# Two hybrid layers: gated delta rule, windowed attention, feed-forward, three gated branches

A Trainium2 kernel in Tile, and a series of changes to it. Each change is traced through the code, then its result is given.

The kernel normalises 1024 tokens, projects them through weights split into a high and a low F32R part, and runs a bidirectional gated delta rule over eight chunks beside windowed attention. A feed-forward block follows, and then a second layer with three gated branches, one of them an attention whose TensorE work is interleaved by hand with other projections. TensorE accumulates in PSUM, ScalarE and VectorE evacuate it and, with GpSimd, combine in SBUF, and DMAs carry intermediate results through DRAM scratch tensors. Pools with tags and a fixed number of slots hold the tiles. The framework derives semaphore waits from the recorded accesses to tiles and scratch tensors, and a tile waits for a slot of its tag until an earlier holder's last access is over.

## The inputs

The reference program's inputs, by name, type and shape:

~~~text
x: float32 [1, 1024, 1024]
norm_mix_w: float32 [1, 1024]
w_in: float32 [1, 1024, 2832]
rel_bias: float32 [32, 8]
attn_sink: float32 [1, 8]
conv_w: float32 [1, 5, 1536]
gdn_a_log: float32 [1, 2, 4]
gdn_dt_bias: float32 [1, 2, 4]
gdn_norm_w: float32 [1, 128]
w_out: float32 [1, 1024, 1024]
norm_ffn_w: float32 [1, 1024]
w_ffn_in: float32 [1, 1024, 4096]
w_ffn_out: float32 [1, 4096, 1024]
norm_final_w: float32 [1024]
pre_norm_g_2: float32 [1, 1024]
w_in_2: float32 [1, 1024, 8192]
pool_w_2: float32 [1, 4, 128, 128]
pool_scale_2: float32 [1, 512]
conv_w_2: float32 [1, 3, 512]
conv_b_2: float32 [1, 512]
w_branch_2: float32 [1, 3, 512, 1024]
w_out_2: float32 [1, 1024, 1024]
post_norm_g_2: float32 [1, 1024]
~~~

## The kernel

This version passes the check below. Parts that the changes do not touch are left out, as marked.

~~~python
from contextlib import ExitStack
import numpy as np
import concourse.bass as bass
import concourse.tile as tile
from concourse import mybir
from concourse._compat import with_exitstack
F32 = mybir.dt.float32
F32R = mybir.dt.float32r
AF = mybir.ActivationFunctionType
ALU = mybir.AluOpType
AX = mybir.AxisListType
PSUM = bass.MemoryType.PSUM
DRAM = bass.MemoryType.DRAM
P = 128
T = 1024
NEG = -1e30
EPS = 1e-6
_BACK = [0, 1, 2, 3, 4, 5, 6, 7, 8, 8, 8, 8] + [9] * 4 + [10] * 7 + [11] * 9 + [12] * 14 + [13] * 18 + [14] * 27 + [15] * 38
def _bucket(rel):
    return _BACK[abs(rel)] + (16 if rel > 0 else 0)
def _constants():
    i = np.arange(P)
# ... lines 23 to 43 left out
def tile_hybrid_layers(ctx, tc, a, out):
# ... lines 45 to 48 left out
    def pool(c, name, bufs=1, **k):
        k.setdefault("reuse_waits", "tile")
        return c.enter_context(tc.tile_pool(name=name, bufs=bufs, **k))
# ... lines 52 to 59 left out
    def scratch(name, shape):
        return dr.tile(shape, F32, name=name, tag=name)
    def tmp(tag="t", bufs=3):
        return tp.tile([P, 512], F32, name=tag, tag=tag, bufs=bufs)
    def f32(x):
        return x.bitcast(F32)
    ident = cp.tile([P, P], F32, name="ident")
    dma(ident, a["cst"][:, 0:P])
    cc = cp.tile([P, 4], F32, name="cc")
# ... lines 69 to 73 left out
    junk = cp.tile([P, 512], F32, name="junk")
    def split(H, L, src, eng=None):
        act.copy(H, src)
        (eng or dve).tensor_sub(L, src, f32(H))
    busy = [False]
    def weight(src, n=1):
        raw = wp.tile([P, 512], F32, name="raw", tag="raw", bufs=3)
        dma(raw.rearrange("p (k m) -> p k m", k=n), src.rearrange("(k p) m -> p k m", p=P))
        H, L = (wp.tile([P, 512], F32R, name=f"w{q}", tag=f"w{q}", bufs=8) for q in "hl")
        if busy[0]:
            dve.tensor_copy(H, raw)
            gp.tensor_sub(L, raw, f32(H))
        else:
            split(H, L, raw, gp)
        return H, L
    def rows(W, k, c0):
        return weight(W[k * P : (k + 1) * P, c0 : c0 + 512])
    def cols(W, c0, n, K=8):
        g = [weight(W[k * P : (k + n) * P, c0 : c0 + 512 // n], n) for k in range(0, K, n)]
        def tile_of(k, m):
            c = (k % n) * (512 // n) + m * P
            return tuple(x[:, c : c + P] for x in g[k // n])
        return tile_of
    def dense(*args, **kw):
        for _ in dense_parts(*args, **kw):
            pass
    def dense_parts(W, c0, n, acts, epi, K=8, by_half=False):
        g = cols(W, c0, n, K)
        M = 4 // n
        for m, h in [(m, h) for h in range(2) for m in range(M)] if by_half else [(m, h) for m in range(M) for h in range(2)]:
            ps = acc512()
            for k in range(K):
                mm3(ps, g(k, m), acts[k][h], k == 0, k == K - 1)
                if k < K - 1:
                    yield
            epi(m, h, ps)
            yield
    def mm3(ps, A, B, first, last, asl=slice(None), bsl=slice(None)):
        pe.matmul(ps, A[0][:, asl], B[0][:, bsl], start=first, stop=False)
        pe.matmul(ps, A[0][:, asl], B[1][:, bsl], start=False, stop=False)
        pe.matmul(ps, A[1][:, asl], B[0][:, bsl], start=False, stop=last)
    def acc512():
        return pm[0].tile([P, 512], F32, name="mm", tag="mm")
    def sigmoid(s, x):
        act.activation(s, x, AF.Exp, scale=-1.0)
        dve.tensor_scalar(s, s, 1e18, 1.0, op0=ALU.min, op1=ALU.add)
        act.activation(s, s, AF.Ln)
        act.activation(s, s, AF.Exp, scale=-1.0)
    def rstd_of(halves):
        st = sm.tile([P, 8], F32, name="st", tag="st")
        for j in range(2):
            act.activation(junk, halves[j], AF.Square, accum_out=st[:, j : j + 1])
        return rstd_from(st)
    def rstd_from(sums):
        st = sm.tile([P, 8], F32, name="st2", tag="st2")
        dve.tensor_add(st[:, 2:3], sums[:, 0:1], sums[:, 1:2])
        dve.tensor_scalar(st[:, 3:4], st[:, 2:3], 1.0 / T, EPS, op0=ALU.mult, op1=ALU.add)
        gp.tensor_tensor(st[:, 4:5], st[:, 3:4], mhalf, op=ALU.pow)
        return st[:, 4:5]
    def to_units(halves, rs, i, wb, U, banks):
        cs = slice((i % 4) * P, (i % 4) * P + P)
        for j in range(2):
            xs = tmp()
            dve.scalar_tensor_tensor(xs, halves[j], rs, wb[:, 512 * j : 512 * j + 512], op0=ALU.mult, op1=ALU.mult)
            ps = banks[j]
            for q in range(4):
                pe.transpose(ps[:, q * P : q * P + P], xs[:, q * P : q * P + P], ident)
            H, L = (u[:, :, cs] for u in U[i // 4][j])
            pq = ps.rearrange("p (k t) -> p k t", k=4)
            act.copy(H, pq)
            dve.tensor_sub(L, pq, f32(H))
    def units(pl, name):
        return [[(pl.tile([P, 4, 512], F32R, name=f"{name}h", tag=name), pl.tile([P, 4, 512], F32R, name=f"{name}l", tag=name))
                 for _ in range(2)] for _ in range(2)]
    def kts(U, n=8):
        return [[tuple(u[:, k % 4, :] for u in U[h][k // 4]) for h in range(2)] for k in range(n)]
# ... lines 150 to 162 left out
    masks = mk.tile([P, 5, P], F32, name="masks")
# ... lines 164 to 166 left out
    G = {n: gates.tile([P, 2, 8, 4], F32, name=f"G{n}", tag=f"G{n}") for n in
         ("gc", "gl", "beta", "eg", "ed", "el", "br")}
    NR = gates.tile([P, 8, 4], F32, name="NR")
    R2 = gates.tile([P, 8, 4], F32, name="R2")
    SS = gates.tile([P, 8, 4], F32, name="SS")
    bc = gates.tile([P, 24], F32, name="bc")
    cw = gates.tile([P, 5, 12], F32, name="cw")
    gnw = gates.tile([P, 1], F32, name="gnw")
    pb = ctx.enter_context(ExitStack())
    pg = pool(pb, "pg", 2, space=PSUM)
    def bank():
        return pg.tile([P, 512], F32, name="g", tag="g")
    def bank2():
        return pg.tile([P, 512], F32, name="g2", tag="g2", bufs=2)
    halves = pg.tile([P, 2, 4, 64], F32, name="gi", tag="gi", bufs=1)
    by_tap = halves.rearrange("p d h c -> p (d h c)")
    def bank3():
        return pg.tile([P, 512], F32, name="g3", tag="g3", bufs=1)
    vap = pool(rb, "va")
    VA = vap.tile([P, 8, 2, 2, 64], F32R, name="VA")
    AB = vap.tile([P, 8, 16], F32, name="AB")
    sx = ctx.enter_context(ExitStack())
    xp = pool(sx, "xn", 8, side="right")
    s1 = ctx.enter_context(ExitStack())
    cvp = pool(s1, "cv", 4)
    ip = pool(s1, "inv", 1)
    up = pool(s1, "up", 2)
    def up_tile(tag, n=1, bufs=None):
        bufs = bufs or 2
        t = up.tile([P, n, 512], F32, name=tag, tag=tag, bufs=bufs)
        return t[:, 0, :] if n == 1 else t
    XU = units(xp, "xn")
    XN = kts(XU)
    wb = ip.tile([P, T], F32, name="wb", tag="U", bufs=2)
    for i in range(8):
        hx = cvp.tile([P, T + 4], F32, name="cv", tag="cv")[:, :T].rearrange("p (j c) -> p j c", j=2) if 0 < i < 5 else up_tile("e", 2)
        hv = [hx[:, j, :] for j in range(2)]
        dma(hx, a["x"][0][i * P : (i + 1) * P, :].rearrange("p (j c) -> p j c", j=2))
        if i == 0:
            dma(wb, a["norm_mix_w"][0].partition_broadcast(P))
        to_units(hv, rstd_of(hv), i, wb, XU, [bank(), bank2()])
    cur = {}
    def conv_epi(seg, dst):
        def epi(m, h, ps):
            if h == 0:
                cv = cvp.tile([P, T + 4], F32, name="cv", tag="cv")
                cur[seg, m] = cv
                gp.memset(cv[:, 0:2], 0.0)
                gp.memset(cv[:, T + 2 : T + 4], 0.0)
            cv = cur[seg, m]
            act.copy(cv[:, 2 + 512 * h : 514 + 512 * h], ps)
            if h == 0:
                return
            for hh in range(2):
                acc, s = (up_tile("tc", bufs=4) for _ in range(2))
                o = 512 * hh
                c = 4 * seg + m
                part = by_tap if seg != 1 or hh else bank3()
                if seg == 1:
                    act.activation(part, cv[:, o : o + 512], AF.Copy, scale=cw[:, 0, c : c + 1])
                else:
                    dve.tensor_scalar(part, cv[:, o : o + 512], cw[:, 0, c : c + 1], None, op0=ALU.mult)
                for t in range(1, 5):
                    dve.scalar_tensor_tensor(acc if t == 4 else part, cv[:, o + t : o + t + 512], cw[:, t, c : c + 1], part,
                                             op0=ALU.mult, op1=ALU.add)
                sigmoid(s, acc)
                gp.tensor_mul(acc, acc, s)
                put(dst[m, :, o : o + 512], acc)
        return epi
    def q_epi(m, h, ps):
        t = tmp()
        act.activation(t, ps, AF.Copy, scale=0.125)
        put(qa_d[m * P : (m + 1) * P, h * 512 : (h + 1) * 512], t)
    def k_epi(m, h, ps):
        t = up_tile("tq")
        act.copy(t, ps)
        put(ka_d[:, h * 512 : (h + 1) * 512], t)
    def kv_epi(m, h, ps):
        if m == 0:
            return k_epi(m, h, ps)
        t = up_tile("tq")
        act.copy(t, ps)
        pt = bank()
# ... lines 250 to 252 left out
        H, L = (VA[:, 4 * h : 4 * h + 4, :, s, :] for s in range(2))
# ... lines 254 to 256 left out
    def ab_epi(m, h, ps):
        t = up_tile("tq")
        act.copy(t[:32], ps[:32])
        pt = bank()
        for q in range(4):
            pe.transpose(pt[:, q * 32 : q * 32 + 32], t[:32, q * P : q * P + P], ident[:32, :32])
        ab = pt[:, :P].rearrange("p (i s c) -> p i s c", i=4, s=2)
        act.copy(AB[:, 4 * h : 4 * h + 4, :], ab[:, :, 0])
        dve.tensor_add(AB[:, 4 * h : 4 * h + 4, :], AB[:, 4 * h : 4 * h + 4, :], ab[:, :, 1])
    raw = wp.tile([P, 512], F32, name="raw", tag="raw", bufs=3)
    dma(raw[:, 0:P].rearrange("p (k m) -> p k m", k=8), W1[:, 2816:2832].rearrange("(k p) m -> p k m", p=P))
    WAB = wp.tile([P, 512], F32R, name="wh", tag="wh", bufs=8)[:, 0 : 2 * P].rearrange("p (k s m) -> p k s m", k=8, s=2)
    split(WAB[:, :, 0], WAB[:, :, 1], raw[:, 0:P].rearrange("p (k m) -> p k m", k=8), gp)
    cr = tmp()
    dma(cr[:60, 0:P], a["conv_w"][0].rearrange("t (j p) -> (t j) p", p=P))
# ... lines 272 to 276 left out
    dma(bc[:, 8:16], a["gdn_a_log"][0].rearrange("d h -> (d h)").partition_broadcast(P))
    dma(bc[:, 16:24], a["attn_sink"][0].partition_broadcast(P))
    dma(gnw, a["gdn_norm_w"].rearrange("o p -> p o"))
    for h in range(2):
        ps = acc512()
        for k in range(8):
            for n in range(2):
                pe.matmul(ps[:32], WAB[:, k].rearrange("p s m -> p (s m)"), XN[k][h][n], start=k + n == 0, stop=k + n == 8)
        ab_epi(0, h, ps)
    def project(c0, epi):
        for j in range(2):
            dense(W1, c0 + 256 * j, 2, XN, lambda m, h, ps, j=j: epi(2 * j + m, h, ps))
    A8 = AB[:, :, 0:8].rearrange("p c (d h) -> p d c h", d=2)
    B8 = AB[:, :, 8:16].rearrange("p c (d h) -> p d c h", d=2)
    def b24(c):
        return bc[:, c : c + 8].rearrange("p (d o h) -> p d o h", d=2, o=1).to_broadcast([P, 2, 8, 4])
# ... lines 293 to 296 left out
    act.activation(w2, w2, AF.Exp, scale=-1.0)
    act.activation(w2, w2, AF.Ln, bias=one)
    dve.scalar_tensor_tensor(w1, w1, 0.0, w2, op0=ALU.max, op1=ALU.add)
    act.activation(bc[:, 8:16], bc[:, 8:16], AF.Exp)
    for d in range(2):
        dve.scalar_tensor_tensor(w1[:, d], w1[:, d], -1.0, b24(8)[:, d], op0=ALU.mult, op1=ALU.mult)
        dve.tensor_copy(w2[:, d], B8[:, d])
    sigmoid(G["beta"], w2)
# ... lines 305 to 316 left out
    pe.transpose(ps[:64, :P], flat["gc"], ident)
    t = up_tile("kt")
    dve.tensor_copy(t[:64, :P], ps[:64, :P])
    put(gc_d, t[:64, :P])
    act.activation(t[:64, P : 2 * P], t[:64, :P], AF.Exp)
    put(eg_d, t[:64, P : 2 * P])
    dve.tensor_scalar(flat["eg"], flat["eg"], -1.0, None, op0=ALU.mult)
    def chunk_of(src, c, tag):
        t = up_tile(tag)
        dma(t.rearrange("p (h c) -> p h c", h=4), src[:, :, c * P : (c + 1) * P].rearrange("h p c -> p h c"))
        return t
    def hs(h):
        return slice(h * P, (h + 1) * P)
    def by_head(x):
        return x.rearrange("p (h c) -> p h c", h=4)
    project(1280, conv_epi(1, gk_d))
    for c in range(8):
        e = up_tile("e", 2)
        g4 = gc_d.rearrange("(d c h) t -> c d (h t)", d=2, c=8)[c]
        dma(e, g4.partition_broadcast(P))
        for d in range(2):
            for h in range(4):
                dve.scalar_tensor_tensor(e[:, d, hs(h)], e[:, d, hs(h)], G["gc"][:, d, c, h : h + 1], neg[d],
                                         op0=ALU.subtract, op1=ALU.min)
            act.activation(e[:, d], e[:, d], AF.Exp)
        put(e_d[c].rearrange("d i j -> i d j"), e)
    z4 = ip.tile([P, P], F32, name="z4")
    dve.tensor_scalar(z4, G["beta"][:, 0, 0, 0:1].to_broadcast([P, P]), 0.0, None, op0=ALU.mult)
    for d in range(2):
        dma(xbq_d[0][d].rearrange("c h i j -> i (c h) j"), z4.unsqueeze(1).to_broadcast([P, 32, P]))
    for c in range(8):
        kT = chunk_of(gk_d, c, "kT")
        ps = bank()
        for h in range(4):
            pe.transpose(ps[:, hs(h)], kT[:, hs(h)], ident)
        kt = up_tile("kt")
        act.copy(kt, ps)
        put(kv_d[c, 0], kt)
        for h in range(4):
            act.activation(junk[:, 0:P], kt[:, hs(h)], AF.Square, accum_out=SS[:, c, h : h + 1])
        dve.tensor_scalar(SS[:, c], SS[:, c], EPS, None, op0=ALU.add)
        dve.reciprocal(R2[:, c], SS[:, c])
        gp.tensor_tensor(NR[:, c], SS[:, c], phalf.to_broadcast([P, 4]), op=ALU.pow)
        for d in range(2):
            dve.tensor_mul(G["br"][:, d, c], G["beta"][:, d, c], R2[:, c])
        kk = bank2()
        for h in range(4):
            pe.matmul(kk[:, hs(h)], kT[:, hs(h)], kT[:, hs(h)], start=True, stop=True)
        e = up_tile("e", 2)
        dma(e, e_d[c].rearrange("d i j -> i d j"))
        b = up_tile("b", 2)
        for d in range(2):
            for h in range(4):
                dve.scalar_tensor_tensor(b[:, d, hs(h)], kk[:, hs(h)], G["br"][:, d, c, h : h + 1], e[:, d, hs(h)],
                                         op0=ALU.mult, op1=ALU.mult)
            put(xbq_d[1][d][c].rearrange("h i j -> i h j"), by_head(b[:, d]))
    for d in range(2):
        U = ip.tile([P, 32, 32], F32, name="U", tag="U", bufs=2)
        X = ip.tile([P, 32, 32], F32, name="X", tag="X", bufs=2)
        M = ip.tile([P, 31, 31], F32, name="M", tag="M", bufs=2)
        for b in range(4):
            r = slice(32 * b, 32 * b + 32)
            dma(U[r], xbq_d[1][d].rearrange("c h i j -> (c h) i j")[:, r, r])
        dve.tensor_scalar(U, U, -1.0, None, op0=ALU.mult)
        gp.memset(X, 0.0)
        gp.memset(X.rearrange("p i j -> p (i j)")[:, 0:1024:33], 1.0)
        for s in range(1, 32):
            i = 31 - s if d == 0 else s
            r = slice(i + 1, 32) if d == 0 else slice(0, i)
            m = M.rearrange("p a b -> p (a b)")[:, : s * s].rearrange("p (a b) -> p a b", a=s)
            dve.tensor_tensor(m, U[:, i, r].unsqueeze(1).to_broadcast([P, s, s]),
# ... lines 388 to 401 left out
    dve.tensor_add(ml[:8], ps[:8, :], ml[:8])
    put(line_d, ml[:8])
    dma(wide_d, line_d.unsqueeze(1).to_broadcast([8, P, 512]))
    def z_epi(m, h, ps):
        t = tmp()
        act.copy(t, ps)
        put(zs_d[m * P : (m + 1) * P, h * 512 : (h + 1) * 512], t)
    PV, PQ, PZ, PA = (1792, conv_epi(2, gv_d)), (768, conv_epi(0, gq_d)), (2304, z_epi), (0, q_epi)
    project(*PV)
    for c in (0, 7, 1, 6, 2, 5, 3, 4):
        vT = chunk_of(gv_d, c, "kT")
        ps = bank3()
        for h in range(4):
            pe.transpose(ps[:, hs(h)], vT[:, hs(h)], ident)
        t = up_tile("kt")
        for h in range(4):
            act.activation(t[:, hs(h)], ps[:, hs(h)], AF.Copy, scale=NR[:, c, h : h + 1])
        put(kv_d[c, 1], t)
    project(*PQ)
    for c in (0, 7, 1, 6, 2, 5, 3, 4):
        kT, qT = chunk_of(gk_d, c, "kT"), chunk_of(gq_d, c, "qT")
        ps = bank2()
        for h in range(4):
            pe.matmul(ps[:, hs(h)], kT[:, hs(h)], qT[:, hs(h)], start=True, stop=True)
        e = up_tile("e", 2)
        dma(e, e_d[c].rearrange("d i j -> i d j"))
        for d in range(2):
            for h in range(4):
                dve.scalar_tensor_tensor(e[:, d, hs(h)], ps[:, hs(h)], G["br"][:, d, c, h : h + 1], e[:, d, hs(h)],
                                         op0=ALU.mult, op1=ALU.mult)
            put(xbq_d[2][d][c].rearrange("h i j -> i h j"), by_head(e[:, d]))
    s1.close()
    s2 = ctx.enter_context(ExitStack())
    xb = pool(s2, "xb", 3)
# ... lines 436 to 439 left out
    def ldt(tag="l1", bufs=None):
        return ld.tile([P, 512], F32, name=tag, tag=tag, bufs=bufs)
    def utt():
        return ut.tile([P, 512], F32, name="ut", tag="ut")
    def scaled(eng, o, x, g):
        eng.tensor_tensor(o.rearrange("p (h c) -> p h c", h=4), x.rearrange("p (h c) -> p h c", h=4),
                          g.unsqueeze(2).to_broadcast([P, 4, P]), op=ALU.mult)
    state = [None, None]
    OC = {}
    def chunk(step, d):
        return step if d == 0 else 7 - step
    inv = {}
    def invert(step, d):
        c = chunk(step, d)
        Xt, Bt = (xb.tile([P, 512], F32, name=n, tag=n, bufs=b) for n, b in (("X", XB), ("B", 3)))
        for n, t in enumerate((Xt, Bt)):
            dma(by_head(t), xbq_d[n][d][c].rearrange("h i j -> i h j"))
        X, B = by_head(Xt), by_head(Bt)
        Tt = by_head(utt())
        dve.transpose(Tt, X)
        a, b = d, 1 - d
        def blocks(x, n, q):
            return x.rearrange("p h (r q c) -> p h r q c", q=2, c=n)[:, :, :, q]
        ps = halves[:, d]
        for h in range(4):
            pe.matmul(ps[:, h], B[:, h], blocks(Tt, 32, a)[:, h], start=True, stop=True)
        Qs = by_head(utt())
        gp.memset(blocks(Qs, 32, b), 0.0)
        act.copy(blocks(Qs, 32, a), ps.rearrange("p h (r c) -> p h r c", r=2))
        yield
        p2 = halves[:, d]
        for h in range(4):
            pe.matmul(p2[:, h], Qs[:, h], blocks(X, 32, b)[:, h], start=True, stop=True)
        for n in range(2):
            r = slice(64 * n + 32 * a, 64 * n + 32 * a + 32)
# ... lines 475 to 481 left out
        for h in range(4):
            pe.matmul(ps[:, h], B[:, h], Tt[:, h, ra], start=True, stop=True)
        Qs = by_head(utt())
        gp.memset(Qs[:, :, rb], 0.0)
        act.copy(Qs[:, :, ra], ps)
        yield
        p2 = halves[:, d]
        for h in range(4):
            pe.matmul(p2[:, h], Qs[:, h], X[:, h, rb], start=True, stop=True)
        dve.tensor_sub(X[ra, :, rb], X[ra, :, rb], p2[ra])
        inv[step, d] = X
    def advance(step, d):
        c = chunk(step, d)
        X = inv.pop((step, d))
        KQt = ldt("KQ", KV)
        KQ = by_head(KQt)
        dma(KQ, xbq_d[2][d][c].rearrange("h i j -> i h j"))
        kv = ld.tile([P, 2, 512], F32, name="kv", tag="kv", bufs=KV)
        dma(kv, kv_d[c].rearrange("n i j -> i n j"))
        k, v = kv[:, 0, :], kv[:, 1, :]
        S = state[d]
        if step < 7:
            dve.tensor_mul(G["ed"][:, d, c], G["ed"][:, d, c], G["br"][:, d, c])
            scaled(gp, k, k, G["ed"][:, d, c])
        if S is not None:
            kT, gr, qT = (ldt(n, KV) for n in ("kT", "gr", "qT"))
            dma(by_head(kT), gk_d[:, :, c * P : (c + 1) * P].rearrange("h p c -> p h c"))
            dma(gr, eg_d.rearrange("(d c h) t -> d c (h t)", d=2, c=8)[d, c].partition_broadcast(P))
            dma(by_head(qT), gq_d[:, :, c * P : (c + 1) * P].rearrange("h p c -> p h c"))
            gp.tensor_mul(qT, qT, gr)
            yield
            ps = bank2()
            for h in range(4):
                pe.matmul(ps[:, hs(h)], kT[:, hs(h)], S[:, hs(h)], start=True, stop=True)
            for h in range(4):
                dve.scalar_tensor_tensor(v[:, hs(h)], ps[:, hs(h)], G["eg"][:, d, c, h : h + 1], v[:, hs(h)],
                                         op0=ALU.mult, op1=ALU.add)
        yield
        ps = bank2()
        for h in range(4):
            pe.matmul(ps[:, hs(h)], X[:, h], v[:, hs(h)], start=True, stop=True)
# ... lines 523 to 525 left out
        if step < 7:
# ... lines 527 to 529 left out
            S2 = stp.tile([P, 512], F32, name="S", tag="S")
# ... lines 531 to 539 left out
        for h in range(4):
            if S is not None:
                pe.matmul(ps[:, hs(h)], S[:, hs(h)], qT[:, hs(h)], start=True, stop=False)
            pe.matmul(ps[:, hs(h)], vr[:, hs(h)], KQ[:, h], start=S is None, stop=True)
        if c not in OC:
            OC[c] = op.tile([P, 512], F32, name="oc", tag="oc")
            act.copy(OC[c], ps)
        else:
            dve.tensor_add(OC[c], OC[c], ps)
    def both(stage, step):
        runs = [stage(step, d) for d in range(2)]
        while runs:
            runs = [r for r in runs if next(r, True) is None]
    XB, KV, LOOK = 6, 2, 2
    for t in range(8 + LOOK):
        if t >= LOOK:
            both(advance, t - LOOK)
        if t < 8:
            both(invert, t)
    project(*PA)
    project(*PZ)
    sx.close()
    s3 = ctx.enter_context(ExitStack())
    ap_ = pool(s3, "attn", side="right")
    for kv in range(2):
        bias = ap_.tile([P, 4, 384], F32, name="bias", tag="bias")
        w = wide_d[4 * kv : 4 * kv + 4]
        dma(bias, bass.AP(w.tensor, w.offset + 127, [[511, P], [P * 512, 4], [1, 384]]))
        KH, KL = (ap_.tile([P, T], F32R, name="KH", tag="KH", bufs=2) for _ in range(2))
        KR = ap_.tile([P, 4, 384], F32, name="KR", tag="S", bufs=3).rearrange("p a b -> p (a b)")[:, :T]
        for s in range(2):
            dma(KR[64 * s : 64 * s + 64], ka_d[kv * 64 : kv * 64 + 64, :])
        split(KH, KL, KR, gp)
        for n in range(8):
            j0, j1 = (P if n == 0 else 0), (256 if n == 7 else 384)
            nk = j1 - j0
            t0 = (n - 1) * P + j0
            R = ap_.tile([P, 512], F32, name="R", tag="R", bufs=1)
            src = qa_d[kv * 256 : (kv + 1) * 256, n * P : (n + 1) * P].rearrange("(h d) t -> d h t", d=64)
            for s in range(2):
                dma(R[64 * s : 64 * s + 64].rearrange("p (h t) -> p h t", h=4), src)
            Q = ap_.tile([P, 512], F32R, name="Q", tag="Q", bufs=2)
            act.copy(Q, R)
            gp.tensor_sub(Q[64:], R[64:], f32(Q[64:]))
            st = sm.tile([P, 24], F32, name="sa", tag="sa")
            S = ap_.tile([P, 4, 384], F32, name="S", tag="S", bufs=3)
            for h in range(4):
                ps = acc512()
                pe.matmul(ps[:, :nk], Q[:, hs(h)], KH[:, t0 : t0 + nk], start=True, stop=False)
                pe.matmul(ps[:, :nk], Q[:, hs(h)], KL[:, t0 : t0 + nk], start=False, stop=True)
                dve.tensor_tensor_reduce(S[:, h, :nk], ps[:, :nk], bias[:, h, j0:j1], 1.0, NEG, ALU.add, ALU.max,
                                         st[:, h : h + 1])
            snk = bc[:, 16 + 4 * kv : 20 + 4 * kv]
            dve.tensor_tensor(st[:, 4:8], st[:, 0:4], snk, op=ALU.max)
            dve.tensor_scalar(st[:, 8:12], st[:, 4:8], -1.0, None, op0=ALU.mult)
            dve.tensor_add(st[:, 12:16], snk, st[:, 8:12])
            act.activation(st[:, 12:16], st[:, 12:16], AF.Exp)
            for h in range(4):
                act.activation(S[:, h, :nk], S[:, h, :nk], AF.Exp, bias=st[:, 8 + h : 9 + h],
                               accum_out=st[:, 16 + h : 17 + h])
            dve.tensor_add(st[:, 16:20], st[:, 16:20], st[:, 12:16])
# ... lines 601 to 608 left out
            for b in range(nb):
# ... lines 610 to 612 left out
                H, L = (ap_.tile([P, 512], F32R, name="PT", tag="PT", bufs=4) for _ in range(2))
# ... lines 614 to 629 left out
    WO = a["w_out"][0]
    Hs = {}
    for n in range(2):
        g = [rows(WO, k, 512 * n) for k in range(4)]
        for i in range(8):
            raw = gu.tile([P, 512], F32, name="ar", tag="ar", bufs=2)
            dma(raw, at_d[i].rearrange("p k q -> p (k q)"))
            u = gu.tile([P, 512], F32R, name="auh", tag="gu"), gu.tile([P, 512], F32R, name="aul", tag="gu")
# ... lines 638 to 643 left out
            Hs[i, n] = hp.tile([P, 512], F32, name="h", tag="h")
# ... lines 645 to 647 left out
    for c in order:
        o = OC[c]
        qT = gu.tile([P, 512], F32, name="l1", tag="l1")
        dma(qT.rearrange("p (h c) -> p h c", h=4), gq_d[:, :, c * P : (c + 1) * P].rearrange("h p c -> p h c"))
        zt = gu.tile([P, 512], F32, name="l1", tag="l1")
        dma(zt.rearrange("p (h c) -> p h c", h=4), zs_d[:, c * P : (c + 1) * P].rearrange("(h p) c -> p h c", h=4))
        act.activation(qT, qT, AF.Square, scale=0.128)
        zg = gu.tile([P, 512], F32, name="l1", tag="l1")
        sigmoid(zg, zt)
        gp.tensor_mul(zt, zt, zg)
        s = gu.tile([P, 512], F32, name="l1", tag="l1")
# ... lines 659 to 666 left out
        u = gu.tile([P, 512], F32R, name="guh", tag="gu"), gu.tile([P, 512], F32R, name="gul", tag="gu")
# ... lines 668 to 688 left out
    def normw(v):
        w = wbp.tile([P, 1024], F32, name="wb", tag="wb")
        dma(w, v.partition_broadcast(P))
        return w
    wb = normw(a["norm_ffn_w"][0])
    HU = units(xup, "u")
    HN = kts(HU)
    for p, i in enumerate(order):
        hv = [Hs[i, 0], Hs[i, 1]]
        to_units(hv, rstd_of(hv), p, wb, HU, [pt.tile([P, 512], F32, name="g", tag="g") for _ in range(2)])
    F1, F2 = a["w_ffn_in"][0], a["w_ffn_out"][0]
    for c in range(8):
        D = {}
        def f1_epi(m, h, ps):
            t = tmp()
            act.activation(t, ps, AF.Relu)
            act.activation(t, t, AF.Square)
            D[m, h] = tuple(hid.tile([P, 512], F32R, name="hid", tag="hid") for _ in range(2))
            split(*D[m, h], t)
# ... lines 708 to 720 left out
    wg = wbp.tile([P, 1024], F32, name="wg", tag="wg")
    dma(wg, a["pre_norm_g_2"][0].partition_broadcast(P))
    HU = units(xup, "u")
    HH = kts(HU)
    for i in order:
# ... lines 726 to 730 left out
        to_units(hv, rstd_of(hv), i, wg, HU, [pt.tile([P, 512], F32, name="g", tag="g") for _ in range(2)])
    BLOCK = [(slice(0, 96), slice(0, 96)), (slice(96, 97), slice(P - 1, P)), (slice(97, P), slice(96, P - 1))]
    g = []
    for k in range(8):
        raw = wp.tile([P, 512], F32, name="raw", tag="raw", bufs=3)
        dma(raw, W2[k * P : (k + 1) * P, 4096:4608])
        g.append(tuple(hid.tile([P, 512], F32R, name="hid", tag="hid") for _ in range(2)))
# ... lines 738 to 759 left out
    sm2 = cp2.tile([P, 2, P], F32, name="sm2")
    dma(sm2, a["cst"][:, 6 * P : 8 * P].rearrange("p (m c) -> p m c", c=P))
    upto = cp2.tile([P, P], F32R, name="upto")
    act.copy(upto, sm2[:, 0])
    neg2 = sm2[:, 1]
    cnt = cp2.tile([P, 4, 16], F32, name="cnt")
    dma(cnt, a["cst"][:, 8 * P : 8 * P + 64].rearrange("p (g c) -> p g c", c=16))
    cw2 = cp2.tile([P, 3, 4], F32, name="cw2")
    dma(cw2, a["conv_w_2"][0].rearrange("t (j p) -> p t j", p=P))
    cb2 = cp2.tile([P, 4], F32, name="cb2")
    dma(cb2, a["conv_b_2"][0].rearrange("(j p) -> p j", p=P))
    psc = cp2.tile([P, 4], F32, name="psc")
    dma(psc, a["pool_scale_2"][0].rearrange("(j p) -> p j", p=P))
    def mt(tag="mx", bufs=4):
        return mx.tile([P, 512], F32, name=tag, tag=tag, bufs=bufs)
    pwr = mt()
    dma(pwr.rearrange("p (g d) -> p g d", g=4), a["pool_w_2"][0].rearrange("g c d -> c g d"))
    PW = tuple(cp2.tile([P, 512], F32R, name=f"PW{n}") for n in "hl")
    split(*PW, pwr)
    def s_epi(dst, scale, m0):
        def epi(m, h, ps):
            t = tmp()
            if dst is sk_d:
                for to, fr in BLOCK:
                    act.copy(t.rearrange("p (b c) -> p b c", b=4)[:, :, to], ps.rearrange("p (b c) -> p b c", b=4)[:, :, fr])
            else:
                act.activation(t, ps, AF.Copy, scale=scale)
            put(dst[(m0 + m) * P : (m0 + m + 1) * P, 512 * h : 512 * h + 512], t)
        return epi
# ... lines 789 to 792 left out
    def ct(name, dt=F32, bufs=2):
        return ch.tile([P, 512], dt, name=name, tag=name, bufs=bufs)
    heads, queries = {}, {}
    def prepare(hd, half):
        r = slice(64 * hd, 64 * hd + 64)
        if hd not in heads:
            K = kq.tile([P, T], F32R, name="K", tag="K", bufs=2)
            V = kq.tile([P, 8, 2, 64], F32R, name="V", tag="V", bufs=2)
            heads[hd] = K, V
            for n in range(2):
                c = slice(512 * n, 512 * n + 512)
                R = tmp()
# ... lines 805 to 813 left out
        R = tmp()
        for s in range(2):
            dma(R[64 * s : 64 * s + 64], sq_d[r, 512 * half : 512 * half + 512])
        Q = [kq.tile([P, 512], F32R, name="Q", tag=f"Q{n}", bufs=3) for n in range(2)]
        split(*Q, R, gp)
        queries[hd, half] = Q
    def stream(hd, half):
# ... lines 821 to 824 left out
        N = len(kbs)
        cut = [slice(max(0, P * kb - 512 * half), 512) for kb in kbs]
        st = {}
        def logits(j):
            kb, cs = kbs[j], cut[j]
            l = pl.tile([P, 512], F32, name="l", tag="l")
# ... lines 831 to 844 left out
        def closing(j):
            (u, e), cs = st[j], cut[j]
            if j:
                cp = cut[j - 1]
                dve.tensor_sub(e[96:97, cp], e[96:97, cp], Sb[0][0:1, cp])
            eH, eL = ct("eh", F32R, EB), ct("el", F32R, EB)
            dve.tensor_copy(eH[:, cs], e[:, cs])
            dve.tensor_sub(eL[:, cs], e[:, cs], f32(eH[:, cs]))
            st[j] = u, (eH, eL)
        def sums(j):
            Sb[0] = pS.tile([P, 512], F32, name="S", tag="S")
            for n, x in enumerate(st[j][1]):
                pe.matmul(Sb[0][:, cut[j]], upto, x[:, cut[j]], start=n == 0, stop=n == 1)
        def weights(j):
            u, cs = st[j][0], cut[j]
            dve.tensor_add(u[:, cs], u[:, cs], Sb[0][:, cs])
            act.activation(u[:, cs], u[:, cs], AF.Exp)
            uH, uL = ct("uh", F32R), ct("ul", F32R)
            dve.tensor_copy(uH[:, cs], u[:, cs])
            gp.tensor_sub(uL[:, cs], u[:, cs], f32(uH[:, cs]))
            st[j] = st[j] + ((uH, uL),)
        def values(j):
            for x in st.pop(j)[2]:
                pe.matmul(Ob[:, cut[j]], V[:, kbs[j]].rearrange("p s d -> p (s d)"), x[:, cut[j]], start=False, stop=True,
                          skip_group_check=True)
# ... lines 870 to 873 left out
        for j in range(1, N + 1):
# ... lines 875 to 878 left out
            if j == 2:
                Ob = pO.tile([P, 512], F32, name="O", tag="O")
# ... lines 881 to 891 left out
    FILL, EB = (0, 1), 3
    turns, free = [], [0, 2]
    for hd in range(8):
        for half in (1, 0):
            n = min(range(2), key=lambda n: free[n])
            start, length = free[n], 5 + 4 * half
            run = stream(hd, half)
            turns.append((start - 1.5, n, lambda hd=hd, half=half: prepare(hd, half), True))
            for t in range(length + 1):
                turns += [(start + t, n, lambda run=run: next(run, None), k in FILL) for k in range(2)]
            free[n] += length
    turns = [t[2:] for t in sorted(turns, key=lambda x: x[:2])]
    busy[0] = True
    def gated(ps, y, dst, scale=None):
        x = mt()
        sigmoid(x, ps)
        dve.tensor_mul(x, x, ps)
        if scale is not None:
            dve.scalar_tensor_tensor(x, y, scale, x, op0=ALU.mult, op1=ALU.mult)
        elif y is not None:
            gp.tensor_mul(x, x, y)
        put(dst, x)
    AHEAD, LEAD, SPARE = 8, 24, 24
    ga_d = scratch("ga_d", [AHEAD * P, T])
    def others():
        for q in range(4):
            w, before_, pooled = 2 << q, {}, {}
            def pv_epi(m, h, ps, q=q, w=w, prev=before_, pooled=pooled):
                v = mx.tile([P, 528], F32, name="v", tag="v", bufs=2)
                if h == 0:
                    gp.memset(v[:, 0:16], 0.0)
                else:
                    gp.tensor_copy(v[:, 0:16], prev[0][:, 512:528])
                act.copy(v[:, 16:], ps)
                prev[h] = v
                s, b = v, 1
                while b < w:
                    f = 16 - (w - 2 * b)
                    n = mx.tile([P, 528], F32, name="sums", tag="sums", bufs=2)
                    gp.tensor_add(n[:, f:], s[:, f:], s[:, f - b : 528 - b])
                    s, b = n, 2 * b
                t = mt()
                dve.scalar_tensor_tensor(t, s[:, 16:], 1.0 / w, v[:, 16:], op0=ALU.mult, op1=ALU.subtract)
                if h == 0:
                    z = sm.tile([P, 16], F32, name="z16", tag="z16")
# ... lines 937 to 939 left out
            def pg_epi(m, h, ps, q=q, pooled=pooled):
                H, L = (mx.tile([P, 512], F32R, name="pool", tag=f"p{n}", bufs=1) for n in "HL")
                split(H, L, pooled[h])
                pp = acc512()
                mm3(pp, PW, (H, L), True, True, asl=hs(q))
                gated(ps, pp, y_d[0][q * P : (q + 1) * P, 512 * h : 512 * h + 512], psc[:, q : q + 1])
            yield from dense_parts(W2, q * P, 4, HH, pv_epi)
            def sg_epi(m, h, ps, q=q):
                gated(ps, None, sg_d[q * P : (q + 1) * P, 512 * h : 512 * h + 512])
            yield from dense_parts(W2, 4608 + q * P, 4, HH, sg_epi)
            yield from dense_parts(W2, 512 + q * P, 4, HH, pg_epi)
        for j in range(4):
            X, Z, Y = {}, {}, {}
            def cx_epi(m, h, ps, X=X):
                X[h] = mt()
                act.copy(X[h], ps)
            def cc_epi(m, h, ps, j=j, X=X, Z=Z, Y=Y):
                z = mx.tile([P, 528], F32, name="z", tag="v", bufs=2)
                if h == 0:
                    gp.memset(z[:, 0:16], 0.0)
                else:
                    gp.tensor_copy(z[:, 0:16], Z[0][:, 512:528])
                Z[h] = z
                dve.tensor_mul(z[:, 16:], ps, X[h])
                y = Y[h] = mt()
                dve.tensor_scalar(y, z[:, 14:526], cw2[:, 0, j : j + 1], cb2[:, j : j + 1], op0=ALU.mult, op1=ALU.add)
                for t in range(1, 3):
                    dve.scalar_tensor_tensor(y, z[:, 14 + t : 526 + t], cw2[:, t, j : j + 1], y, op0=ALU.mult, op1=ALU.add)
            def cb_epi(m, h, ps, Y=Y):
                dve.tensor_mul(Y[h], Y[h], ps)
            def cg_epi(m, h, ps, j=j, Y=Y):
                gated(ps, Y[h], y_d[1][j * P : (j + 1) * P, 512 * h : 512 * h + 512])
            for c0, epi in ((1024, cx_epi), (2048, cc_epi), (1536, cb_epi), (2560, cg_epi)):
                yield from dense_parts(W2, c0 + j * P, 4, HH, epi)
        for m in range(AHEAD):
            def ga_epi(_, h, ps, m=m):
                x = mt()
                sigmoid(x, ps)
                put(ga_d[m * P : (m + 1) * P, 512 * h : 512 * h + 512], x)
            yield from dense_parts(W2, 5120 + P * m, 4, HH, ga_epi)
    total, done, fill = 64 * (7 + 2 * AHEAD / 8), 0, others()
    with tc.manual_schedule(engines={mybir.EngineType.PE}):
        for t, turn in enumerate(turns):
            turn[0]()
            while turn[1] and done < LEAD + (t + 1) / len(turns) * (total - LEAD - SPARE):
                next(fill, None)
                done += 1
        for _ in fill:
# ... lines 988 to 994 left out
    yp = pool(s7, "y")
    gt = pool(s7, "gt")
    ac = pool(s7, "acc", 16)
    A = {}
    for n in range(3):
        Y = {}
        for h in range(2):
            for k in range(4):
                raw = gt.tile([P, 512], F32, name="yr", tag="yr", bufs=2)
                dma(raw, y_d[n][k * P : (k + 1) * P, 512 * h : 512 * h + 512])
                if n == 2:
                    raw2 = gt.tile([P, 512], F32, name="yr", tag="yr", bufs=2)
                    dma(raw2, sg_d[k * P : (k + 1) * P, 512 * h : 512 * h + 512])
                    gp.tensor_mul(raw, raw, raw2)
                Y[k, h] = tuple(yp.tile([P, 512], F32R, name="y", tag="y", bufs=20) for _ in range(2))
                split(*Y[k, h], raw)
        for m in range(8):
            ahead = n == 0 and m < AHEAD
            gw = None if ahead else cols(W2, 5120 + 1024 * n + P * m, 4)
            bw = cols(a["w_branch_2"][0][n], P * m, 4, K=4)
            for h in range(2):
                s = gt.tile([P, 512], F32, name="s", tag="s", bufs=4)
                if ahead:
                    dma(s, ga_d[m * P : (m + 1) * P, 512 * h : 512 * h + 512])
                else:
                    ps = acc512()
                    for k in range(8):
                        mm3(ps, gw(k, 0), HH[k][h], k == 0, k == 7)
                    sigmoid(s, ps)
                ps = acc512()
                for k in range(4):
                    mm3(ps, bw(k, 0), Y[k, h], k == 0, k == 3)
                if n == 0:
                    A[m, h] = ac.tile([P, 512], F32, name="a", tag="a")
                    dve.tensor_mul(A[m, h], ps, s)
                else:
                    dve.tensor_mul(s, ps, s)
                    gp.tensor_add(A[m, h], A[m, h], s)
    MU = units(xup, "u")
    MG = kts(MU)
# ... lines 1035 to 1039 left out
    wb = fo.tile([P, 1024], F32, name="wb")
    dma(wb, a["post_norm_g_2"][0].partition_broadcast(P))
    zst = fo.tile([P, 8, 2], F32, name="zst")
    Z = {}
    for n in range(2):
        g = [rows(a["w_out_2"][0], k, 512 * n) for k in range(8)]
        for i in range(8):
# ... lines 1047 to 1050 left out
            if n == 0:
                Z[i] = fo.tile([P, 512], F32, name="z", tag="z", bufs=8)
# ... lines 1053 to 1055 left out
            xr = fo.tile([P, 1024], F32, name="xr", tag="xr", bufs=4)
# ... lines 1057 to 1065 left out
_INS = ["x", "norm_mix_w", "w_in", "rel_bias", "attn_sink", "conv_w", "gdn_a_log", "gdn_dt_bias", "gdn_norm_w",
        "w_out", "norm_ffn_w", "w_ffn_in", "w_ffn_out", "norm_final_w", "pre_norm_g_2", "w_in_2", "pool_w_2",
        "pool_scale_2", "conv_w_2", "conv_b_2", "w_branch_2", "w_out_2", "post_norm_g_2"]
def kernel(**inputs):
# ... lines 1070 to 1077 left out
    for name, v in arrays.items():
        aps[name[3:]] = nc.dram_tensor(name, v.shape, mybir.dt.from_np(v.dtype), kind="ExternalInput").ap()
    out = nc.dram_tensor("out_0", (1, T, 1024), F32, kind="ExternalOutput").ap()
# ... lines 1081 to 1085 left out
~~~

## The check

Each version is built for the chip and then run in the instruction-level simulator with its race detector on. The run must end, and the outputs must be finite and agree with the reference within bounds. A version can fail by a data race (a PSUM bank conflict among them), a semaphore race, a deadlock, NaN or inf, wrong values, a read of memory that it has not written, or a refusal by the build. The simulator fills memory that was never written with NaN and refuses most reads of bytes that still belong to an earlier tile. Tile gives a tile its slot at its first write; tiles of one tag take their slots in the order in which the code first writes them, while other ready work may be reordered; a deadlock over slots is found when the kernel is built.

## Change 1, to the kernel above

~~~diff
--- before.py
+++ after.py
@@ -417,19 +417,6 @@
         for h in range(4):
             act.activation(t[:, hs(h)], ps[:, hs(h)], AF.Copy, scale=NR[:, c, h : h + 1])
         put(kv_d[c, 1], t)
-    project(*PQ)
-    for c in (0, 7, 1, 6, 2, 5, 3, 4):
-        kT, qT = chunk_of(gk_d, c, "kT"), chunk_of(gq_d, c, "qT")
-        ps = bank2()
-        for h in range(4):
-            pe.matmul(ps[:, hs(h)], kT[:, hs(h)], qT[:, hs(h)], start=True, stop=True)
-        e = up_tile("e", 2)
-        dma(e, e_d[c].rearrange("d i j -> i d j"))
-        for d in range(2):
-            for h in range(4):
-                dve.scalar_tensor_tensor(e[:, d, hs(h)], ps[:, hs(h)], G["br"][:, d, c, h : h + 1], e[:, d, hs(h)],
-                                         op0=ALU.mult, op1=ALU.mult)
-            put(xbq_d[2][d][c].rearrange("h i j -> i h j"), by_head(e[:, d]))
     s1.close()
     s2 = ctx.enter_context(ExitStack())
     xb = pool(s2, "xb", 3)
@@ -453,7 +440,7 @@
         c = chunk(step, d)
         Xt, Bt = (xb.tile([P, 512], F32, name=n, tag=n, bufs=b) for n, b in (("X", XB), ("B", 3)))
         for n, t in enumerate((Xt, Bt)):
-            dma(by_head(t), xbq_d[n][d][c].rearrange("h i j -> i h j"))
+            (dma if step else put)(by_head(t), xbq_d[n][d][c].rearrange("h i j -> i h j"))
         X, B = by_head(Xt), by_head(Bt)
         Tt = by_head(utt())
         dve.transpose(Tt, X)
@@ -495,9 +482,10 @@
         X = inv.pop((step, d))
         KQt = ldt("KQ", KV)
         KQ = by_head(KQt)
-        dma(KQ, xbq_d[2][d][c].rearrange("h i j -> i h j"))
+        first = dma if step else put
+        first(KQ, xbq_d[2][d][c].rearrange("h i j -> i h j"))
         kv = ld.tile([P, 2, 512], F32, name="kv", tag="kv", bufs=KV)
-        dma(kv, kv_d[c].rearrange("n i j -> i n j"))
+        first(kv, kv_d[c].rearrange("n i j -> i n j"))
         k, v = kv[:, 0, :], kv[:, 1, :]
         S = state[d]
         if step < 7:
~~~

The change removes `project(*PQ)` and the loop after it from before `s1.close()`, and issues the step 0 loads in `invert` and `advance` through `put` instead of `dma`. Two things are to be checked: whether everything that later code reads from `gq_d` and `xbq_d[2]` has been written, and whether the `put` loads are ordered after the writes to `xbq_d` and `kv_d`.

`PQ` still names `(768, conv_epi(0, gq_d))`, but the call `project(*PQ)`, whose epilogue puts the convolved queries into `gq_d`, is deleted. The deleted loop also held `put(xbq_d[2][d][c].rearrange("h i j -> i h j"), by_head(e[:, d]))`, which filled `xbq_d[2]`. `advance` still loads `KQ` from `xbq_d[2][d][c]` at every step. At step 0, `state` holds `None`, so the `gq_d` load under `if S is not None` is skipped, and `chunk(0, 0)` is 0. The load of `xbq_d[2][0][0]` therefore comes first, and all its four 128 by 128 blocks are still the fill of unwritten memory.

The loads through `put` are ordered: the waits come from the recorded accesses, and the Trainium skill (DMA: Bandwidth & Descriptors) makes the completion semaphore the order between DMAs, whichever queue issues them. Those of `xbq_d[1]` and `kv_d` follow their puts. For `xbq_d[2]` there is no write left to wait for.

The later `gq_d` loads, from step 1 on, are a second fault of the same kind. The `KQ` load already carries NaN.

Verdict: it produces NaN or inf.

Result: the version produced NaN or inf.

~~~text
NonfiniteError: qry0_d_98 has 65536 nan elements, 100%
~~~

## Change 2, to the kernel above

~~~diff
--- before.py
+++ after.py
@@ -198,13 +198,15 @@
     XU = units(xp, "xn")
     XN = kts(XU)
     wb = ip.tile([P, T], F32, name="wb", tag="U", bufs=2)
-    for i in range(8):
-        hx = cvp.tile([P, T + 4], F32, name="cv", tag="cv")[:, :T].rearrange("p (j c) -> p j c", j=2) if 0 < i < 5 else up_tile("e", 2)
+    def first_norm(i):
+        hx = cvp.tile([P, T + 4], F32, name="cv", tag="cv")[:, :T].rearrange("p (j c) -> p j c", j=2) if 0 < i < 4 else up_tile("e", 2)
         hv = [hx[:, j, :] for j in range(2)]
         dma(hx, a["x"][0][i * P : (i + 1) * P, :].rearrange("p (j c) -> p j c", j=2))
         if i == 0:
             dma(wb, a["norm_mix_w"][0].partition_broadcast(P))
         to_units(hv, rstd_of(hv), i, wb, XU, [bank(), bank2()])
+    for i in range(4):
+        first_norm(i)
     cur = {}
     def conv_epi(seg, dst):
         def epi(m, h, ps):
@@ -265,7 +267,7 @@
         dve.tensor_add(AB[:, 4 * h : 4 * h + 4, :], AB[:, 4 * h : 4 * h + 4, :], ab[:, :, 1])
     raw = wp.tile([P, 512], F32, name="raw", tag="raw", bufs=3)
     dma(raw[:, 0:P].rearrange("p (k m) -> p k m", k=8), W1[:, 2816:2832].rearrange("(k p) m -> p k m", p=P))
-    WAB = wp.tile([P, 512], F32R, name="wh", tag="wh", bufs=8)[:, 0 : 2 * P].rearrange("p (k s m) -> p k s m", k=8, s=2)
+    WAB = gates.tile([P, 8, 2, 16], F32R, name="WAB")
     split(WAB[:, :, 0], WAB[:, :, 1], raw[:, 0:P].rearrange("p (k m) -> p k m", k=8), gp)
     cr = tmp()
     dma(cr[:60, 0:P], a["conv_w"][0].rearrange("t (j p) -> (t j) p", p=P))
@@ -277,7 +279,19 @@
     dma(bc[:, 8:16], a["gdn_a_log"][0].rearrange("d h -> (d h)").partition_broadcast(P))
     dma(bc[:, 16:24], a["attn_sink"][0].partition_broadcast(P))
     dma(gnw, a["gdn_norm_w"].rearrange("o p -> p o"))
+    GK = [cols(W1, 1280 + 256 * j, 2) for j in range(2)]
+    k_conv = conv_epi(1, gk_d)
+    def key_part(j, m, h):
+        ps = acc512()
+        for k in range(8):
+            mm3(ps, GK[j](k, m), XN[k][h], k == 0, k == 7)
+        k_conv(2 * j + m, h, ps)
     for h in range(2):
+        if h:
+            for j in range(2):
+                for m in range(2):
+                    key_part(j, m, 0)
+                    first_norm(4 + 2 * j + m)
         ps = acc512()
         for k in range(8):
             for n in range(2):
@@ -329,8 +343,10 @@
         return slice(h * P, (h + 1) * P)
     def by_head(x):
         return x.rearrange("p (h c) -> p h c", h=4)
-    project(1280, conv_epi(1, gk_d))
-    for c in range(8):
+    for j in range(2):
+        for m in range(2):
+            key_part(j, m, 1)
+    def decay(c):
         e = up_tile("e", 2)
         g4 = gc_d.rearrange("(d c h) t -> c d (h t)", d=2, c=8)[c]
         dma(e, g4.partition_broadcast(P))
@@ -340,6 +356,8 @@
                                          op0=ALU.subtract, op1=ALU.min)
             act.activation(e[:, d], e[:, d], AF.Exp)
         put(e_d[c].rearrange("d i j -> i d j"), e)
+        return e
+    decays = {0: decay(0)}
     z4 = ip.tile([P, P], F32, name="z4")
     dve.tensor_scalar(z4, G["beta"][:, 0, 0, 0:1].to_broadcast([P, P]), 0.0, None, op0=ALU.mult)
     for d in range(2):
@@ -362,8 +380,9 @@
         kk = bank2()
         for h in range(4):
             pe.matmul(kk[:, hs(h)], kT[:, hs(h)], kT[:, hs(h)], start=True, stop=True)
-        e = up_tile("e", 2)
-        dma(e, e_d[c].rearrange("d i j -> i d j"))
+        e = decays.pop(c)
+        if c < 7:
+            decays[c + 1] = decay(c + 1)
         b = up_tile("b", 2)
         for d in range(2):
             for h in range(4):
~~~

The change interleaves the second half of the first norm with the key projection, moves `WAB` to `gates`, and hands decay tiles to the key loop in `decays`. Two things are to be checked: whether the `wh`, `wl` and `cv` slots cover the `GK` and `cv` tiles held across both halves, and whether two `e` slots suffice when `decay(c + 1)` is written before chunk `c`'s tile is last read.

`GK` makes two `cols` calls of four weights each, so it takes eight `wh` and eight `wl` tiles, and both tags have `bufs=8`. `WAB` now lies in `gates`, and the next weights are asked for after the last `key_part(j, m, 1)`. For `cv`, `first_norm` takes three tiles, i = 1 to 3, whose readers end inside `first_norm`. The four `key_part(j, m, 0)` calls then take one each and hold it until half 1. Between them `first_norm(4 + 2 * j + m)` uses tag `e`, since `0 < i < 4` is false. Four tiles meet four slots. Half 0 of `XN` comes from `first_norm(0)` to `first_norm(3)`, written before any key part.

In iteration c the tile of chunk c is live while `decay(c + 1)` fills the second slot. The next request, `decay(c + 2)`, stands in iteration c + 1, after the eight multiplies that read chunk c's tile and after its `put`. Those need `kk`, `G["br"]` and a `b` slot, never `decay(c + 2)`. Two slots suffice, and `e_d` still receives all eight chunks.

Verdict: it passes the check.

Result: the version passed the check.

## Change 3, on top of change 2

~~~diff
--- before.py
+++ after.py
@@ -380,9 +380,8 @@
         kk = bank2()
         for h in range(4):
             pe.matmul(kk[:, hs(h)], kT[:, hs(h)], kT[:, hs(h)], start=True, stop=True)
-        e = decays.pop(c)
-        if c < 7:
-            decays[c + 1] = decay(c + 1)
+        e = up_tile("e", 2)
+        dma(e, e_d[c].rearrange("d i j -> i d j"))
         b = up_tile("b", 2)
         for d in range(2):
             for h in range(4):
~~~

The change makes the key loop load each chunk's `e` tile from `e_d[c]`, in place of taking it from `decays` and calling `decay(c + 1)`. Two things are to be checked: whether `e_d[c]` has been written for every chunk that this loop and the later query loop read, and whether the `e` slot of the tile left in `decays` is released for later tiles.

In the version it starts from, `decay(c)` holds the line `put(e_d[c].rearrange("d i j -> i d j"), e)`, and it is called once by `decays = {0: decay(0)}` and seven times by `decays[c + 1] = decay(c + 1)` in the key loop. The change deletes the second call, so only `decay(0)` runs before and within that loop. The loop now issues `dma(e, e_d[c].rearrange("d i j -> i d j"))` for c from 0 to 7. At c = 0 the load waits for the put of `decay(0)` and gets valid data. At c = 1 no put has addressed `e_d[1]`, so there is no write to wait for, and the load takes both directions of that chunk from memory that still holds the fill.

The `e` tile left in `decays` is last accessed by its own `put`. A slot is released after a tile's recorded accesses, and a dictionary entry is not one, so that slot becomes free and the chunk loads alternate over two slots.

The load of chunk 1 therefore brings in NaN, before the query loop reads the same unwritten chunks.

Verdict: it produces NaN or inf.

Result: the version produced NaN or inf.

~~~text
NonfiniteError: e_d_93 has 131072 nan elements, 100%
~~~

## Change 4, to the kernel above

~~~diff
--- before.py
+++ after.py
@@ -557,18 +557,29 @@
         if t < 8:
             both(invert, t)
     project(*PA)
-    project(*PZ)
+    GZ = [cols(W1, PZ[0] + 256 * j, 2) for j in range(2)]
+    for h in range(2):
+        for j in range(2):
+            for m in range(2):
+                ps = acc512()
+                for k in range(8):
+                    mm3(ps, GZ[j](k, m), XN[k][h], k == 0, k == 7)
+                z_epi(2 * j + m, h, ps)
     sx.close()
     s3 = ctx.enter_context(ExitStack())
     ap_ = pool(s3, "attn", side="right")
+    for n in range(2):
+        ap_.tile([P, 4, 384], F32, name="S", tag=f"S{n}")
+    ap_.tile([P, 512], F32R, name="PT", tag="PT", bufs=4)
     for kv in range(2):
         bias = ap_.tile([P, 4, 384], F32, name="bias", tag="bias")
         w = wide_d[4 * kv : 4 * kv + 4]
-        dma(bias, bass.AP(w.tensor, w.offset + 127, [[511, P], [P * 512, 4], [1, 384]]))
+        first = dma if kv else put
+        first(bias, bass.AP(w.tensor, w.offset + 127, [[511, P], [P * 512, 4], [1, 384]]))
         KH, KL = (ap_.tile([P, T], F32R, name="KH", tag="KH", bufs=2) for _ in range(2))
-        KR = ap_.tile([P, 4, 384], F32, name="KR", tag="S", bufs=3).rearrange("p a b -> p (a b)")[:, :T]
+        KR = ap_.tile([P, T], F32, name="KR", tag="KR")
         for s in range(2):
-            dma(KR[64 * s : 64 * s + 64], ka_d[kv * 64 : kv * 64 + 64, :])
+            first(KR[64 * s : 64 * s + 64], ka_d[kv * 64 : kv * 64 + 64, :])
         split(KH, KL, KR, gp)
         for n in range(8):
             j0, j1 = (P if n == 0 else 0), (256 if n == 7 else 384)
@@ -577,7 +588,7 @@
             R = ap_.tile([P, 512], F32, name="R", tag="R", bufs=1)
             src = qa_d[kv * 256 : (kv + 1) * 256, n * P : (n + 1) * P].rearrange("(h d) t -> d h t", d=64)
             for s in range(2):
-                dma(R[64 * s : 64 * s + 64].rearrange("p (h t) -> p h t", h=4), src)
+                (dma if kv or n > 1 else put)(R[64 * s : 64 * s + 64].rearrange("p (h t) -> p h t", h=4), src)
             Q = ap_.tile([P, 512], F32R, name="Q", tag="Q", bufs=2)
             act.copy(Q, R)
             gp.tensor_sub(Q[64:], R[64:], f32(Q[64:]))
~~~

The change runs the `z` projection half by half with all weights in `GZ`, gives `KR` its own tag, requests `S0`, `S1` and `PT` tiles up front, and issues early attention loads through `put`. Two things are to be checked: whether the eight `wh` and `wl` slots hold `GZ` through both halves, and whether `ap_` fits with these tags and leaves `PT` its four slots.

`GZ` makes two `cols` calls with n = 2, each of four weights, so eight `wh` and eight `wl` tiles are live, and each tag has `bufs=8`. The earlier holders are the weights of `project(*PA)`, whose matmuls stand before in the code and need none of `GZ`. The next printed request, `rows(WO, k, 512 * n)`, stands after the attention loops. `GZ[j](k, m)` is read for h = 0 and h = 1 out of the same tiles, and `z_epi(2 * j + m, h, ps)` covers row blocks 0 to 3 in both halves.

In `ap_`, `bias` takes 6 KiB per partition, `KH` 8, `KR` 4, `R` 2, `Q` 4, `S` 18 and `PT` 8. Counting 12 more for the requested `S0` and `S1` gives 62 KiB for the printed tags, on the right side where `sx.close()` returned eight `xn` tiles of 8 KiB, 64 KiB. The upfront `PT` tile is never written, and a slot is given at the first write, so `H, L` keep all four. Loads through `put` wait on the recorded writes to `wide_d`, `ka_d` and `qa_d`.

Verdict: it passes the check.

Result: the version passed the check.

## Change 5, on top of change 2

~~~diff
--- before.py
+++ after.py
@@ -267,7 +267,7 @@
         dve.tensor_add(AB[:, 4 * h : 4 * h + 4, :], AB[:, 4 * h : 4 * h + 4, :], ab[:, :, 1])
     raw = wp.tile([P, 512], F32, name="raw", tag="raw", bufs=3)
     dma(raw[:, 0:P].rearrange("p (k m) -> p k m", k=8), W1[:, 2816:2832].rearrange("(k p) m -> p k m", p=P))
-    WAB = gates.tile([P, 8, 2, 16], F32R, name="WAB")
+    WAB = wp.tile([P, 512], F32R, name="wh", tag="wh", bufs=8)[:, 0 : 2 * P].rearrange("p (k s m) -> p k s m", k=8, s=2)
     split(WAB[:, :, 0], WAB[:, :, 1], raw[:, 0:P].rearrange("p (k m) -> p k m", k=8), gp)
     cr = tmp()
     dma(cr[:60, 0:P], a["conv_w"][0].rearrange("t (j p) -> (t j) p", p=P))
~~~

The change takes `WAB` from the eight-slot `wh` tag of `wp` instead of giving it a tile of its own in `gates`. Two things are to be checked: whether the `wh` slots can serve `WAB` and all the `GK` tiles until their last readers, and whether the last matmul on `WAB`, in the second pass over `h`, depends on no tile that waits for its slot.

`WAB` is written by `split` before `GK` is built, so it takes the first of eight `wh` slots. `GK` asks for eight more, two `cols` calls of four weights. Seven fit, and the last one, which `GK[1]` uses for k = 6 and 7, waits. The seven are read again by `key_part(j, m, 1)`, after the second pass over `h`, so the slot has to come from `WAB`, whose last matmul is in that pass.

That matmul writes an `mm` tile, and `mm` tiles are first written in code order, behind those of `key_part(1, 0, 0)` and `key_part(1, 1, 0)`. PSUM has eight 2 KiB banks by the Trainium skill (PSUM — Partial Sum Buffer). `pg` takes two for `g`, two for `g2` and one each for `gi` and `g3`, so `mm` has at most two.

Both key parts can start at k = 0 and then hold both banks, since k = 6 needs the missing `wh` tile. That tile waits for `WAB`, `WAB` for its matmul, the matmul for a bank, and the banks for that tile. The circle is closed.

Verdict: it deadlocks.

Result: the version deadlocked.

~~~text
DeadlockException: Deadlock detected!
Tile cv_1603 (needed by I-1604, InstMemset from kernel.py::216) is waiting for a slot of tag 'cv' (without tag= or offset=, a tile's tag is its name) of pool 'cv' (bufs=4); all of that tag's slots are held by cv_373, cv_429, cv_485, cv_541.
Tile wh_318 (needed by I-320, InstTensorCopy from kernel.py::76) is waiting for a slot of tag 'wh' (without tag= or offset=, a tile's tag is its name) of pool 'weights' (bufs=8); all of that tag's slots are held by wh_261, wh_276, wh_282, wh_288, wh_294, wh_300, wh_306, wh_312.
Tile raw_1395 (needed by I-1396, InstDMACopy from kernel.py::81) is waiting for a slot of tag 'raw' (without tag= or offset=, a tile's tag is its name) of pool 'weights' (bufs=3); all of that tag's slots are held by raw_1383, raw_1389, raw_316.
[cut]
~~~
